# A change to a kernel

A Trainium2 kernel in raw Bass. Each change is traced through the code before it is run; then its result is given, and at the end why.

## The inputs

From the reference program:

~~~python
D_MODEL = 1024
BATCH = 1
SEQ = 128
DEPTH = 4
DEC_BATCH = 1
DEC_SEQ = 128
PAST_LEN = 128
GRID_W = 64
N_MIXERS = 4
N_LAYERS_FOURIER = (DEPTH + 3) // 4
N_LAYERS_NA = (DEPTH + 2) // 4
N_LAYERS_GMLP = (DEPTH + 1) // 4
N_LAYERS_SSD = DEPTH // 4
N_MOD = 6
EPS = 1e-6
NEG_INF = -1e30
FNET_GROUPS = 8
FNET_GROUP_DIM = D_MODEL // FNET_GROUPS
NA_HEADS = 16
NA_HEAD_DIM = D_MODEL // NA_HEADS
NA_WIN_ROWS_MAX = 8
NA_WIN_COLS = 16
NA_COL_BLOCK = 16
NA_COL_BAND = NA_COL_BLOCK + NA_WIN_COLS
CTX_Q_BLOCK = 128
GMLP_CHUNK = 128
GMLP_DFF = 2 * D_MODEL
GMLP_GROUPS = 8
GMLP_GROUP_DIM = GMLP_DFF // GMLP_GROUPS
SSD_D_INNER = 2 * D_MODEL
SSD_HEAD_DIM = 64
SSD_HEADS = SSD_D_INNER // SSD_HEAD_DIM
SSD_GROUPS = 8
SSD_STATE = 128
SSD_CONV = 4
SSD_CHUNK = 128
SSD_CONV_DIM = SSD_D_INNER + 2 * SSD_GROUPS * SSD_STATE
SSD_PROJ = SSD_D_INNER + SSD_CONV_DIM + 2 * SSD_HEADS
MOE_GROUPS = 4
MOE_EXPERTS_PER_GROUP = 4
MOE_EXPERTS = MOE_GROUPS * MOE_EXPERTS_PER_GROUP
~~~

The reference program's inputs, by name, type and shape:

~~~text
x_prompt: float32 [1, 128, 1024]
x_sample: float32 [1, 128, 1024]
cache_k: float32 [1, 1, 16, 128, 64]
cache_v: float32 [1, 1, 16, 128, 64]
state_ssm_fwd: float32 [1, 1, 32, 64, 128]
state_ssm_bwd: float32 [1, 1, 32, 64, 128]
c: float32 [1, 1024]
c_ctx: float32 [1024]
ada_w: float32 [4, 1024, 6144]
ada_b: float32 [4, 6144]
norm1_g: float32 [4, 1024]
norm2_g: float32 [4, 1024]
final_g: float32 [1024]
fnet_w_o: float32 [1, 1024, 1024]
na_w_qkv: float32 [1, 1024, 3072]
na_w_o: float32 [1, 1024, 1024]
na_rpb: float32 [1, 16, 15, 31]
gmlp_w_in: float32 [1, 1024, 4096]
gmlp_g_v: float32 [1, 2048]
gmlp_w_s: float32 [1, 8, 128, 128]
gmlp_b_s: float32 [1, 8, 128]
gmlp_w_out: float32 [1, 2048, 1024]
ssd_w_in: float32 [1, 1024, 6208]
ssd_conv_w: float32 [1, 4, 4096]
ssd_conv_b: float32 [1, 4096]
ssd_a_log: float32 [1, 2, 32]
ssd_dt_bias: float32 [1, 2, 32]
ssd_d_skip: float32 [1, 32]
ssd_g_norm: float32 [1, 2048]
ssd_w_out: float32 [1, 2048, 1024]
moe_w_gr: float32 [4, 1024, 4]
moe_b_gr: float32 [4, 4]
moe_w_er: float32 [4, 1024, 16]
moe_b_er: float32 [4, 16]
moe_w_gate: float32 [4, 16, 1024, 512]
moe_w_up: float32 [4, 16, 1024, 512]
moe_w_down: float32 [4, 16, 512, 1024]
~~~

## The kernel

This version passes the check below. Parts that the changes do not touch are left out, as marked.

~~~python
import numpy as np
import concourse.bass as bass
from concourse import mybir
from contextlib import ExitStack
FP32 = mybir.dt.float32
ALU = mybir.AluOpType
ACT = mybir.ActivationFunctionType
AX = mybir.AxisListType
P = 128
D = 1024
DC = D // P
S = 2
# ... lines 13 to 15 left out
RING = 4
SLOT_COLS = 512
# ... lines 18 to 26 left out
HPG = 4
# ... lines 28 to 31 left out
CAP = 64
SLOTS = 2 * CAP
LOGITS = 32
PAIRS = E // 2
GATHERS = 4 * (PAIRS - 1)
MERGES = 2 * (PAIRS - 1)
ROUNDS = 3
ROUND_COLS = NMOD * D // ROUNDS
QUARTERS = 4
def ada_names(l, rounds=range(ROUNDS)):
# ... lines 42 to 53 stand in the diff
    for j, m in enumerate(mains):
        out += [m] + after.get(j, [])
# ... lines 56 to 63 stand in the diff
for _x in range(PAIRS):
    MOE += [f"G{_x}.0", f"G{_x}.1", f"U{_x}.0", f"U{_x}.1"]
    if _x:
        MOE += [f"D{_x - 1}.0", f"D{_x - 1}.1"]
MOE += [f"D{PAIRS - 1}.0", f"D{PAIRS - 1}.1"]
LOADS = [(n, w) for n in range(DEPTH) for w in MIX[n] + MOE]
AT = {nw: k for k, nw in enumerate(LOADS)}
LAST = PAIRS - 1
def issued(n):
# ... lines 73 to 79 stand in the diff
def places():
    room, before, use = [None] * len(LOADS), [None] * len(LOADS), [0] * len(LOADS)
    last, uses, entered = {}, [0] * (RING + 3), set()
    for k in ISSUE:
        n, w = LOADS[k]
        expert = w[0] in "GUD" and "." in w
        start = AT[n, "G0.0"]
        if n and w in ("G0.0", "G0.1"):
# ... lines 88 to 101 stand in the diff
        room[k], before[k], use[k] = b, last.get(b), uses[b]
        last[b] = k
        uses[b] += 1
    return room, before, use
ROOM, BEFORE, USE = places()
FIRST_IN = {(b, n): min((i for i, k in enumerate(ISSUE) if ROOM[k] == b and LOADS[k][0] == n), default=None)
            for b in range(RING, RING + 3) for n in range(DEPTH)}
VECS = [("g1", DEPTH * DC), ("g2", DEPTH * DC), ("ada_b", DEPTH * NMOD * DC), ("cond", DC * S),
        ("gv", GDFF // P), ("gn", 2 * D // P), ("conv_w", 4 * XBC // P), ("conv_b", XBC // P)]
# ... lines 111 to 117 left out
def build(nc, a, o):
    ctx = ExitStack()
    with ctx:
# ... lines 121 to 124 left out
        ring = sb("ring", [P, RING, DC * SLOT_COLS])
        hid = sb("hid", [P, S, D])
        xn = sb("xn", [P, S, D])
        at = sb("at", [P, DC, T])
        gate = sb("gate", [P, 2, S, D])
        acc = sb("acc", [P, S, D])
# ... lines 131 to 134 left out
        adarow = sb("adarow", [P, SLOT_COLS])
        gaterow = sb("gaterow", [P, SLOT_COLS])
# ... lines 137 to 144 left out
        outtmp = sb("outtmp", [P, 2, SLOT_COLS])
# ... lines 146 to 151 left out
        of_late = ctx.enter_context(nc.sbuf_tensor("of_late", [P, 2, CAP], mybir.dt.int32))
# ... lines 153 to 159 left out
        def carve(at0, *shape):
# ... lines 161 to 165 left out
            elif len(shape) == 3:
# ... lines 167 to 172 left out
        ysb = carve(3328, 2, D)
        sgl = carve(5376, 1, FF)
        actv = carve(5888, 1, FF)
        squares = [carve(10240, 1, D), carve(5376, 1, D)]
        actT = carve(6400, 2, FF // P, P)
        vactT = adarow[:, :].rearrange("p (c n) -> p c n", c=FF // P)
        finalg = carve(0, 1, D)
        routers = carve(3072, 1, DEPTH * (DC + 1) * NR)
        rooms = [ring[:, i, :] for i in range(RING)] + [arena[:, 7424:11520], arena[:, 11520:15616]]
# ... lines 182 to 185 left out
        vtok = carve(4096, S, D)
        kcT = carve(6144, DC, P)
        vctx = carve(7168, 1, D)
# ... lines 189 to 201 left out
        zs = carve(8192, S, 2 * D)
# ... lines 203 to 220 left out
        gate_rows = nc.dram_tensor("gate_rows", (DEPTH, 2, S, D), FP32, kind="Internal").ap()
        psum = ctx.enter_context(nc.psum_tensor("psum", [P, 8, 512], FP32))
        ps = [psum[:, i, :] for i in range(8)]
        def bank(i, *shape):
# ... lines 225 to 227 left out
            elif len(shape) == 3:
# ... lines 229 to 235 left out
        def slot(k):
            return rooms[ROOM[k]].rearrange("p (c n) -> p c n", c=DC)
        spill_w = [gate[:, 0, :, :].rearrange("p s n -> p (s n)"), acc[:, :, :].rearrange("p s n -> p (s n)")]
        def slot_rows(k):
            return rooms[ROOM[k]].rearrange("p (c n) -> p c n", c=2)
        def slot_half(k, c, h):
            half = spill_w[h] if ROOM[k] == RING + 2 else rooms[ROOM[k]][:, h * 2048:(h + 1) * 2048]
            return half.rearrange("p (c n) -> p c n", c=c)
        full = [sem(f"ring_full{i}") for i in range(RING + 3)]
        slot_done = sem("slot_done")
# ... lines 246 to 251 left out
        ada_mm, ada_ev = sem("ada_mm"), sem("ada_ev")
        turn_mm, mod_ready = sem("turn_mm"), sem("mod_ready")
# ... lines 254 to 299 left out
        def row_bank(x, i):
            return {LAST - 1: (4, 5, 0, 1), LAST: (2, 3, 4, 5)}.get(x, (6, 7, 1, 2))[i]
        def block_of(w, rows0, cols):
            return w[rows0:rows0 + D, cols].rearrange("(c p) n -> p c n", p=P)
        ctx.enter_context(nc.allow_non_contiguous_dma("small constants, weight blocks by rows"))
        block = ctx.enter_context(nc.Block())
        @block.sync
        def _(sp):
            def room_free(k):
                n = LOADS[k][0]
                if BEFORE[k] is not None:
                    sp.wait_ge(slot_done, BEFORE[k] + 1)
                if ROOM[k] >= RING and ISSUE[FIRST_IN[ROOM[k], n]] == k:
                    if ROOM[k] == RING + 2:
                        sp.wait_ge(h_ready, 8 * n + 4)
                    elif n == 1:
                        sp.wait_ge(ot_ready, S * DC)
                    elif n == 2:
                        sp.wait_ge(sp_ev, SG)
                    elif n == 3:
                        sp.wait_ge(yt_mm, S * SG)
                        sp.wait_ge(ysq, S)
            def load(k, dst, src):
                room_free(k)
                sp.dma_start(dst, src).then_inc(full[ROOM[k]], 16)
            def dense_of(n, w):
                kind, j = w[0], int(w[1:]) if w != "DT" else 0
                if kind == "O":
                    if n == 0:
                        return block_of(a["fnet_w_o"][0], 0, slice(j * SLOT_COLS, (j + 1) * SLOT_COLS))
                    if n == 1:
                        return block_of(a["na_w_o"][0], 0, slice(j * SLOT_COLS, (j + 1) * SLOT_COLS))
                    w_out = a["gmlp_w_out"] if n == 2 else a["ssd_w_out"]
                    return block_of(w_out[0], j % 2 * D, slice(j // 2 * SLOT_COLS, (j // 2 + 1) * SLOT_COLS))
                src, j = {"Q": (a["na_w_qkv"], j), "I": (a["gmlp_w_in"], j), "X": (a["ssd_w_in"], 4 + j), "Z": (a["ssd_w_in"], j)}[kind]
                return block_of(src[0], 0, slice(j * SLOT_COLS, (j + 1) * SLOT_COLS))
            sp.dma_start(vecs[:, :], a["vecs"]).then_inc(vecs_in, 16)
            for k in ISSUE:
                n, w = LOADS[k]
                l = LAYERS[n]
                if k == 1:
                    sp.dma_start(mats[:, :, :], a["mats"]).then_inc(mats_in, 16)
                if k == AT[0, "A0.2.0"]:
                    sp.dma_start(routers[:, 0, 0:128], a["wgr"].rearrange("p l c e -> p (l c e)")).then_inc(consts_in, 16)
                    sp.dma_start(routers[:, 0, 128:640], a["wer"].rearrange("p l c e -> p (l c e)")).then_inc(consts_in, 16)
                    sp.dma_start(routers[:, 0, 640:656], a["moe_b_gr"].rearrange("l e -> (l e)").partition_broadcast(P)).then_inc(consts_in, 16)
                    sp.dma_start(routers[:, 0, 656:720], a["moe_b_er"].rearrange("l e -> (l e)").partition_broadcast(P)).then_inc(consts_in, 16)
                if k == 2:
                    sp.dma_start(hid[:, 0, :], a["x_prompt"][0]).then_inc(x_in, 16)
                    sp.dma_start(hid[:, 1, :], a["x_sample"][0]).then_inc(x_in, 16)
                if "." not in w:
                    if w == "DT":
                        load(k, slot(k)[:, :, 0:64], block_of(a["ssd_w_in"][0], 0, slice(2 * D + XBC, 2 * D + XBC + 64)))
                    else:
                        load(k, slot(k), dense_of(n, w))
                elif w[0] == "A":
                    la, r, q = (int(x) for x in w[1:].split("."))
                    rows = a["ada_w"][la].rearrange("(c p) n -> p c n", p=P)
                    load(k, slot_rows(k), rows[:, 2 * q:2 * q + 2, r * ROUND_COLS:(r + 1) * ROUND_COLS])
                else:
# ... lines 360 to 372 stand in the diff
                    with sp.If(flag > 0):
                        sp.wait_ge(v_go, 1 * n + 1)
                        with sp.Fori(0, E) as e:
                            for q, wn in enumerate(("moe_w_gate", "moe_w_up", "moe_w_down")):
                                if q == 0:
                                    sp.wait_ge(v_y, e * 2 + (33 * n + 1))
                                else:
                                    sp.wait_ge(v_gu, e * 2 + (33 * n + 1 + q))
                                rows = a[wn][l].rearrange("e (c p) n -> e p c n", p=P)[bass.ds(e, 1)]
                                for h in range(2):
                                    c = 4 if q < 2 else 2
                                    dst = spill_w[h].rearrange("p (c n) -> p c n", c=c)
                                    src = rows[:, :, c * h:c * h + c, :].rearrange("o p c n -> p (o c) n")
                                    sp.dma_start(dst, src).then_inc(v_w, 16)
                    with sp.Else():
                        sp.sem_inc(v_w, 96 * E)
        @block.gpsimd
        def _(pool):
# ... lines 391 to 481 left out
            pool.wait_ge(slot_done, AT[DEPTH - 1, f"U{LAST - 1}.1"] + 1)
# ... lines 483 to 493 left out
        def _(pe):
            def arrive(k):
                pe.wait_ge(full[ROOM[k]], (32 if ROOM[k] == RING + 2 else 16) * (USE[k] + 1))
# ... lines 497 to 501 left out
            def dense_tok(k, s, dst, src=at, c0=0, nk=DC, start=True, stop=True, cols=SLOT_COLS, wc0=0):
# ... lines 503 to 515 left out
            def map_part(n, s, j, kk, src, halves):
                k = AT[n, f"O{j * halves + kk}"]
                arrive(k)
                if n == 2 and s == 0:
                    pe.wait_ge(sp_ev, SG // 2 * (kk + 1))
                last = dense_tok(k, s, ps[out_bank(n, j, s)][:, :], src, kk * DC, DC, kk == 0, kk == halves - 1)
                if s:
                    last.then_inc(slot_done, 1)
                elif kk == halves - 1:
# ... lines 525 to 537 stand in the diff
                                     half == 0, half == 1, wc0=half * DC // 2)
                    if half == 0:
                        ada_turned(0, 2)
                last.then_inc(slot_done, 1)
            def scan_map(n, s, j, q):
                k = AT[n, f"O{2 * j + q // 2}"]
                arrive(k)
# ... lines 545 to 547 left out
                if s and q % 2:
                    last.then_inc(slot_done, 1)
            def ada_slot(n, w):
                l, r, q = (int(x) for x in w[1:].split("."))
                k = AT[n, w]
                arrive(k)
                if q == 0 and 3 * l + r:
                    pe.wait_ge(ada_ev, 3 * l + r)
                for c in range(2):
                    for g in range(4):
                        last = nc.tensor.matmul(ps[7][32 * g:32 * g + 32, :], condp[:, 2 * q + c, :],
                                                slot_rows(k)[:, c, g * SLOT_COLS:(g + 1) * SLOT_COLS],
                                                start=(q == 0 and c == 0), stop=False)
                last.then_inc(slot_done, 1)
                if q == QUARTERS - 1:
                    for m in range(4):
                        for g in range(4):
                            hh, i = divmod(l * NMOD * DC + r * 16 + g * 4 + m, 96)
                            last = nc.tensor.matmul(ps[7][32 * g:32 * g + 32, m * P:(m + 1) * P],
                                                    mats[0:96, MAT_AT["ident"], i:i + 1].to_broadcast([96, 32]),
                                                    biasT[0:96, hh, :], start=False, stop=(m == 3))
                    last.then_inc(ada_mm, 1)
            def ada_turned(l, r):
                pe.wait_ge(ada_ev, 3 * l + r + 1)
                if 3 * l + r:
                    pe.wait_ge(mod_ready, 3 * l + r)
                r0, r1 = ((0, P), (64, P), (0, 64))[r]
                g0, g1 = r0 // 32, r1 // 32
                chosen = mats[r0:r1, MAT_AT["ident"], :].rearrange("p (g i) -> p g i", g=4)[:, g0:g1, 0:S]
                turned = bank(6, NMOD * DC, S)[:, r * 16:(r + 1) * 16, :].rearrange("p (g m) s -> p g m s", g=4)
                for m in range(4):
                    last = nc.tensor.matmul(turned[:, g0:g1, m, :], adarow[r0:r1, m * P:(m + 1) * P], chosen, start=True, stop=True)
                last.then_inc(turn_mm, 1)
            def ada_after(n, j):
                if j in TURNED[n]:
                    ada_turned(*TURNED[n][j])
                for w in late_ada(n)[1].get(j, []):
                    ada_slot(n, w)
# ... lines 586 to 592 left out
            def norm_transposes(n, which):
                for s in range(S):
                    stream_turned(n, which, s)
                    if n == 1:
                        if s == 0:
                            ada_slot(1, "A1.0.3")
                        else:
                            ada_turned(1, 0)
                    elif n and which == 0:
                        for w in late_ada(n)[0][s + 1:s + 2]:
                            ada_slot(n, w)
# ... lines 604 to 627 left out
            for n, l in enumerate(LAYERS):
                if n == 0:
                    for q in range(QUARTERS):
                        ada_slot(0, f"A0.0.{q}")
                    ada_turned(0, 0)
                elif n == 1:
                    for q in range(3):
                        ada_slot(1, f"A1.0.{q}")
                else:
                    ada_slot(n, late_ada(n)[0][0])
# ... lines 638 to 640 left out
                if l == 0:
# ... lines 642 to 657 left out
                            nc.tensor.matmul(dst, src[:, gi, 0, :], mat("seq_c"), start=True, stop=False)
                            last = nc.tensor.matmul(dst, src[:, gi, 1, :], mat("seq_ns"), start=False, stop=True)
                        last.then_inc(f2_mm, 1)
                    for u in range(9):
                        if u < 8:
# ... lines 663 to 671 stand in the diff
                    for j in range(6):
                        k = AT[n, f"Q{j}"]
                        arrive(k)
                        if j < 4:
                            for mh in range(2):
# ... lines 677 to 681 left out
                                last.then_inc(slot_done if mh else qk_mm, 1)
                        else:
                            for s in range(S):
                                b = 2 * (j - 4) + s
                                pe.wait_ge(qk_ev, 5 + b)
                                last = dense_tok(k, s, ps[b][:, :])
                                last.then_inc(slot_done if s else v_mm, 1)
                        ada_after(n, j)
                    pe.wait_ge(mod_ready, 3 * (n + 1))
                    for h in range(2):
# ... lines 692 to 698 stand in the diff
                    def scores(u):
                        s, j = divmod(u, DC)
                        if u >= 2:
                            pe.wait_ge(e_ready, u - 1)
                        dst = psum[:, 2 * (u % 2):2 * (u % 2) + 2, :]
# ... lines 704 to 730 left out
                                last = nc.tensor.matmul(dst, vctx[:, 0, cols], pT[:, 2 * hh + 1, :], start=False, stop=True)
                        last.then_inc(av_mm, 1)
                    U = S * DC
                    for i in range(U + 3):
                        if i < U:
# ... lines 736 to 743 stand in the diff
                    map_part(n, 0, 0, 0, oT, 1)
                    map_part(n, 0, 1, 0, oT, 1)
                    map_part(n, 1, 0, 0, oT, 1)
                    stream_turned(n, 1, 0)
                    map_part(n, 1, 1, 0, oT, 1)
                elif l == 2:
                    for i, j in enumerate(V_FIRST):
                        k = AT[n, f"I{j}"]
                        arrive(k)
                        for x in range(2):
# ... lines 754 to 761 left out
                            last.then_inc(slot_done if x else m_mm, 1)
# ... lines 763 to 765 left out
                    for g in range(SG):
# ... lines 767 to 769 left out
                            pe.wait_ge(m_ev, 13 + g)
                        for ci in range(2):
                            for s in range(S):
                                c = 2 * g + ci
# ... lines 774 to 780 stand in the diff
                    for j in range(2):
                        if j:
                            stream_turned(n, 1, 0)
                        for kk in range(2):
                            map_part(n, 1, j, kk, uT, 2)
                else:
                    k = AT[n, "DT"]
                    arrive(k)
                    for s in range(S):
                        last = dense_tok(k, s, ps[4][:, s * 64:(s + 1) * 64], cols=64)
                    last.then_inc(slot_done, 1)
                    for j in range(8):
                        k = AT[n, f"X{j}"]
                        arrive(k)
                        for x in range(2):
# ... lines 796 to 800 left out
                            last.then_inc(slot_done if x else x_mm, 1)
# ... lines 802 to 815 left out
                    k_z = AT[n, "Z0"]
                    def z_half(j, s, half, dst):
                        last = dense_tok(k_z + j, s, dst, c0=half * DC // 2, wc0=half * DC // 2, nk=DC // 2,
                                         start=(half == 0), stop=(half == 1))
                        if half:
                            last.then_inc(slot_done if s else z_mm, 1)
                    arrive(k_z)
                    for s in range(S):
                        pe.wait_ge(x_cv, 13 + s)
                        for half in range(2):
                            z_half(0, s, half, ps[s][:, :])
                    pe.wait_ge(x_act, 16)
                    pe.wait_ge(mod_ready, 3 * (n + 1))
# ... lines 829 to 863 left out
                    for i in range(S * SG + 1):
                        if i + 1 < S * SG:
                            group_inputs(i + 1)
                        if 1 <= i <= 12:
                            e = (i - 1) // 2
                            s, j = divmod(e, 3)
                            if i % 2:
                                arrive(k_z + j + 1)
# ... lines 872 to 891 left out
                            stream_turned(n, 1, 0)
                        for q in range(4):
                            scan_map(n, 1, j, q)
                if n == 0:
# ... lines 896 to 907 stand in the diff
                nc.tensor.matmul(of_pos[:, 1, :], mat("t_lt"), sel16[:, 1, :], start=True, stop=False)
                nc.tensor.matmul(of_pos[:, 1, :], mat("ones"), sel16[:, 0, :], start=False, stop=True)
                nc.tensor.matmul(of_pos[:, 2, :], mat("ones"), sel16[:, 0, :], start=True, stop=True)
                nc.tensor.matmul(of_pos[:, 3, :], mat("ones"), sel16[:, 0, :], start=True, stop=False)
# ... lines 912 to 931 left out
                def gather(x, t):
# ... lines 933 to 940 left out
                        for cc in range(4):
                            c = 4 * t + cc
                            last = nc.tensor.transpose(bank(4 + s, 4, P)[:, cc, :], xn[:, s, c * P:(c + 1) * P], onehot[:, s, :])
                        last.then_inc(xg_mm, 1)
# ... lines 945 to 953 stand in the diff
                            pe.wait_ge(xg_ev, 2 * PAIRS * n + h + 1)
# ... lines 955 to 963 stand in the diff
                def up_product(x):
                    pe.wait_ge(act_ready, PAIRS * n + x)
                    if x >= 2:
                        pe.wait_ge(out_scaled, 4 * (PAIRS * n + x - 2) + 3)
# ... lines 968 to 974 left out
                        last = nc.tensor.transpose(bank(2, 4, P)[:, c, :], actv[:, 0, c * P:(c + 1) * P], mat("ident"))
                    last.then_inc(actT_mm, 1)
                def down_product(x, between=None):
                    pe.wait_ge(actT_ev, PAIRS * n + x + 1)
# ... lines 979 to 996 stand in the diff
                    pe.wait_ge(gt_ev, G + 1)
                    pe.wait_ge(actT_ev, min(G + 2, PAIRS * (n + 1)))
                    if x >= LAST - 1:
                        pe.wait_ge(xg_ev, 2 * PAIRS * (n + 1))
# ... lines 1001 to 1003 left out
                    for i in range(4):
                        s, j = divmod(i, 2)
                        nc.tensor.matmul(ps[row_bank(x, i)][:, :], ghT[:, x % 3, s * P:(s + 1) * P], ysb[:, x % 2, j * SLOT_COLS:(j + 1) * SLOT_COLS],
                                         start=True, stop=True).then_inc(out_mm, 1)
                def spilled():
                    pe.wait_ge(actT_ev, PAIRS * n + LAST + 1)
                    pe.wait_ge(y_ev, PAIRS * n + LAST)
                    pe.wait_ge(out_scaled, 4 * (PAIRS * n + LAST))
# ... lines 1012 to 1014 left out
                    with pe.Fori(0, E) as e:
# ... lines 1016 to 1023 left out
                        for s in range(S):
# ... lines 1025 to 1031 left out
                            for j in range(2):
                                for c in range(FF // P):
                                    last = nc.tensor.matmul(ps[6 + j][:, :], vactT[:, c, :],
                                                            spill_w[c // 2].rearrange("p (c n) -> p c n", c=2)[:, c % 2, j * SLOT_COLS:(j + 1) * SLOT_COLS],
                                                            start=(c == 0), stop=(c == FF // P - 1))
                            last.then_inc(v_y, 1)
                    pe.wait_ge(v_added, 33 * n + 2 * E + 1)
                pe.wait_ge(tok_ev, 4 * (n + 1))
                gather_first()
                for x in range(PAIRS):
# ... lines 1042 to 1052 stand in the diff
                        gather(x + 1, 1)
                    if x == LAST:
                        pe.wait_ge(ov_known, n + 1)
                        flag = pe.value_load(ovi[0:1, 0:1], min_val=0, max_val=1)
                        with pe.If(flag > 0):
# ... lines 1058 to 1062 left out
                down_product(LAST)
                scatter(LAST)
        @block.scalar
        def _(act):
# ... lines 1067 to 1072 left out
            def ada_evicted(l, r):
                act.wait_ge(ada_mm, 3 * l + r + 1)
                if 3 * l + r:
                    act.wait_ge(turn_mm, 3 * l + r)
                if r == 0:
                    A(adarow[:, :], ps[7][:, :], ACT.Copy).then_inc(ada_ev, 1)
                elif r == 1:
                    if l:
                        act.wait_ge(gate_saved, 64 * (l - 1) + 32)
                    A(gaterow[0:64, :], ps[7][0:64, :], ACT.Copy)
                    A(adarow[64:P, :], ps[7][64:P, :], ACT.Copy).then_inc(ada_ev, 1)
                else:
                    if l:
                        act.wait_ge(gate_saved, 64 * l)
                    A(adarow[0:64, :], ps[7][0:64, :], ACT.Copy)
                    A(gaterow[64:P, :], ps[7][64:P, :], ACT.Copy).then_inc(ada_ev, 1)
            def late_evicted(n, j):
                if j in EVICTED[n]:
                    ada_evicted(*EVICTED[n][j])
# ... lines 1092 to 1120 left out
            for n, l in enumerate(LAYERS):
                norm_stats(n, 0)
                if n < 2:
                    ada_evicted(n, 0)
                norm_scaled(n, 0)
                if l == 0:
# ... lines 1127 to 1131 left out
                    ada_evicted(0, 1)
                elif l == 1:
                    for u in range(8):
                        j, mh = divmod(u, 2)
                        if mh:
                            act.wait_ge(slot_done, AT[n, f"Q{j}"] + 1)
                        else:
                            act.wait_ge(qk_mm, j + 1)
                        if u < 4:
                            A(qT[:, 2 * u:2 * u + 2, :], bank(u % 4, 2, T), ACT.Copy, scale=HD ** -0.5).then_inc(qk_ev, 1)
                        else:
# ... lines 1143 to 1149 stand in the diff
                            w = P * (1 + i // DC)
                            act.wait_ge(nm_ready, i + 1)
                            if i >= 3:
                                act.wait_ge(t_mm, i - 2)
                            for hh in range(2):
# ... lines 1155 to 1164 left out
                elif l == 2:
                    for u in range(16):
                        i, x = divmod(u, 2)
                        j = V_FIRST[i]
                        if x:
                            act.wait_ge(slot_done, AT[n, f"I{j}"] + 1)
# ... lines 1171 to 1187 left out
                else:
# ... lines 1189 to 1195 left out
                    for u in range(17):
                        if u < 16:
                            j, x = divmod(u, 2)
                            if x:
                                act.wait_ge(slot_done, AT[n, f"X{j}"] + 1)
# ... lines 1201 to 1217 left out
                    def gate_z(j, s, src):
                        if s:
                            act.wait_ge(slot_done, AT[n, f"Z{j}"] + 1)
# ... lines 1221 to 1276 left out
                for s in range(S):
                    stream_stats(n, 1, s)
                    if n == 0 and s == 0:
                        ada_evicted(0, 2)
# ... lines 1281 to 1299 left out
                def y_evicted(x):
                    act.wait_ge(slot_done, AT[n, f"D{x}.1"] + 1)
                    A(ysb[:, x % 2, :].rearrange("p (j n) -> p j n", j=2), psum[:, 6:8, :], ACT.Copy).then_inc(y_ev, 1)
                def spilled():
                    with act.Fori(0, E) as e:
                        for s in range(S):
                            act.wait_ge(v_gu, e * 2 + (33 * n + 2))
                            act.wait_ge(v_act, e * 2 + (33 * n + s + 1))
                            A(sgl[:, 0, :], ps[s][:, :], ACT.Silu).then_inc(v_sg, 1)
# ... lines 1309 to 1314 stand in the diff
                    A(sgl[:, 0, :], ps[0][:, :], ACT.Silu).then_inc(sg_ready, 1)
                    if x == 0:
                        gathered(1, 0)
                    act.wait_ge(actT_mm, PAIRS * n + x + 1)
                    A(actT[:, x % 2, :, :], bank(2, 4, P), ACT.Copy).then_inc(actT_ev, 1)
                    if x:
                        y_evicted(x - 1)
                        if x < LAST:
                            gathered(x + 1, 0)
                    if x < LAST:
                        gathered(x + 1, 1)
                    if x == LAST:
# ... lines 1327 to 1336 left out
        def _(dve):
# ... lines 1338 to 1350 left out
            def norm_root(t, s):
                dve.wait_ge(sq_done, S * t + s + 1)
                root_input(s, 2 + s, D, var_ready)
# ... lines 1354 to 1373 left out
            def modulation(l, r):
                modt = modts[l % 2]
                dve.wait_ge(turn_mm, 3 * l + r + 1)
                if r == 0 and l >= 2:
                    dve.wait_ge(at_act, S * 2 * (l - 1))
                cols = (slice(0, 16), slice(24, 32), slice(32, 40))[r]
                V.tensor_copy(modt[:, cols, :], bank(6, NMOD * DC, S)[:, cols, :]).then_inc(mod_ready, 1)
                if r != 1:
                    w = r // 2
                    dve.wait_ge(mod_ready, 3 * l + r + 1)
                    g = vec("g1" if w == 0 else "g2")[:, l * DC:(l + 1) * DC]
                    V.scalar_tensor_tensor(gscs[l % 2][:, w, :, :], modt[:, (3 * w + 1) * DC:(3 * w + 2) * DC, :], 1.0,
                                           g.unsqueeze(2).to_broadcast([P, DC, S]), ALU.add, ALU.mult).then_inc(gsc_ready, 1)
            def add_mixer(n, k_last):
                t = 2 * n + 1
                for i in range(2 * S):
                    s, j = divmod(i, 2)
                    if s:
                        dve.wait_ge(slot_done, k_last[j] + 1)
# ... lines 1393 to 1404 left out
                    if i == 2:
                        if n == 0:
                            modulation(0, 2)
# ... lines 1408 to 1459 left out
            def spill_known(n):
                link(V.scalar_tensor_tensor(wspill[:, :, :], place[:, :, :], float(CAP), w16[:, :, :], ALU.is_gt, ALU.mult))
                link(V.tensor_scalar(spilt[:, 0:E], posr[:, S + 1, :], float(CAP), None, ALU.is_gt))
                link(V.tensor_reduce(spilt[:, E:E + 1], spilt[:, 0:E], AX.X, ALU.max))
                V.tensor_copy(ovi[:, :], spilt[:, E:E + 1]).then_inc(ov_known, 1)
            def onehot_first(n):
# ... lines 1466 to 1468 left out
                shape = [P, S, 2, CAP]
                heads = lambda v: v.rearrange("p s (e j) -> p s e j", e=2)
                of_pair = lambda v: v.rearrange("p s (e x) -> p s e x", e=2)[:, :, :, 0:1].to_broadcast(shape)
                slots = mats[:, MAT_AT["iota"], 1:CAP + 1].unsqueeze(1).unsqueeze(1).to_broadcast(shape)
# ... lines 1473 to 1477 left out
            def permutations(n):
# ... lines 1479 to 1481 left out
                link(V.tensor_scalar(taken[:, 1:S + 1, :], posr[:, S:S + 2, :], float(CAP), None, ALU.min))
                link(V.tensor_scalar(before, posr[:, 0:S, :], float(CAP), None, ALU.min))
                link(V.tensor_tensor(before, before, taken[:, 0:S, :], ALU.subtract))
                link(V.tensor_tensor(count, taken[:, 1:S + 1, :], taken[:, 0:S, :], ALU.subtract))
                link(V.scalar_tensor_tensor(kept, posr[:, 0:S, :], float(CAP), sel16[:, :, :], ALU.is_lt, ALU.mult))
# ... lines 1487 to 1493 left out
                link(V.scalar_tensor_tensor(v, v, float(CAP), of_half(count, 1), ALU.is_ge, ALU.mult))
# ... lines 1495 to 1498 left out
                link(V.scalar_tensor_tensor(at_b, of_half(posr[:, 0:S, :], 1), float(CAP), of_half(kept, 1), ALU.add, ALU.mult))
# ... lines 1500 to 1513 left out
            def merged(n, x, t):
                if t == 0:
                    starts = taken[:, 1, :].rearrange("p (e x) -> p e x", e=2)[:, :, x:x + 1].to_broadcast([P, 2, CAP])
                    link(V.tensor_tensor(of_late[:, :, :], mats[:, MAT_AT["iota"], 0:CAP].unsqueeze(1).to_broadcast([P, 2, CAP]), starts, ALU.is_ge))
# ... lines 1518 to 1522 left out
            for n, l in enumerate(LAYERS):
                if n == 0:
# ... lines 1525 to 1532 left out
                    modulation(0, 0)
                if n == 1:
                    modulation(1, 0)
                for s in range(S):
                    stream_modulated(n, 0, s)
                if l == 0:
# ... lines 1539 to 1548 left out
                    modulation(0, 1)
                    add_mixer(n, [AT[n, "O0"], AT[n, "O1"]])
                elif l == 1:
                    dve.wait_ge(small_in[1], 48)
                    link(V.tensor_tensor(rpb, rpb, mat("na_mask").unsqueeze(1).to_broadcast([P, HEADS, P]), ALU.add))
                    modulation(n, 1)
                    modulation(n, 2)
                    for j in range(2):
                        for s in range(S):
                            if s:
                                dve.wait_ge(slot_done, AT[n, f"Q{4 + j}"] + 1)
                            else:
                                dve.wait_ge(v_mm, j + 1)
                            V.tensor_copy(vtok[:, s, j * 512:(j + 1) * 512], ps[2 * j + s][:, :]).then_inc(v_ev, 1)
# ... lines 1563 to 1569 stand in the diff
                            s, j = divmod(i, DC)
                            dve.wait_ge(s_mm, i + 1)
                            sc = psum[:, 2 * (i % 2):2 * (i % 2) + 2, 0:P * (1 + s)]
                            if s:
                                link(V.tensor_tensor(sc[:, :, 0:P], sc[:, :, 0:P], rpb[:, 2 * j:2 * j + 2, :], ALU.add))
# ... lines 1575 to 1588 left out
                    add_mixer(n, [AT[n, "O0"], AT[n, "O1"]])
                elif l == 2:
                    modulation(n, 1)
                    modulation(n, 2)
                    for s in range(S):
                        dve.wait_ge(vsq, s + 1)
                        root_input(6 + s, 8 + s, GDFF, vvar)
# ... lines 1596 to 1602 stand in the diff
                        dve.wait_ge(sp_mm, g + 1)
                        for ci in range(2):
                            c = 2 * g + ci
                            link(V.scalar_tensor_tensor(
                                gt[:, ci, :].rearrange("p (s t) -> p s t", s=S),
# ... lines 1608 to 1611 left out
                    add_mixer(n, [AT[n, "O1"], AT[n, "O3"]])
                else:
                    dve.wait_ge(slot_done, AT[n, "DT"] + 1)
# ... lines 1615 to 1635 left out
                    for u in range(16):
                        if u in (2, 6):
                            modulation(n, u // 4 + 1)
# ... lines 1639 to 1659 left out
                    def group_operands(u):
# ... lines 1661 to 1664 left out
                        rows = (ttri2 if u % 2 else ttri).rearrange("p d (h l) -> p d h l", h=HPG)
                        for h in range(HPG):
                            hh = g * HPG + h
                            last = V.scalar_tensor_tensor(segs[:, u % 2, h * P:(h + 1) * P], rows[:, 0, h, :], adt[:, s, hh:hh + 1], rows[:, 1, h, :],
# ... lines 1669 to 1697 left out
                    def y_root_input(s):
                        dve.wait_ge(ysq, s + 1)
                        root_input(12 + s, 14 + s, 2 * D, yvar)
# ... lines 1701 to 1708 left out
                    add_mixer(n, [AT[n, "O1"], AT[n, "O3"]])
# ... lines 1710 to 1715 left out
                def activated(x):
                    dve.wait_ge(sg_ready, PAIRS * n + x + 1)
                    dve.wait_ge(slot_done, AT[n, f"U{x}.1"] + 1)
# ... lines 1719 to 1723 left out
                def add_rows(x, i):
# ... lines 1725 to 1730 left out
                    if x:
                        dve.wait_ge(out_added, 4 * (LAST * n + x - 1) + i + 1)
                    last = V.tensor_tensor(hid[:, s, cols], hid[:, s, cols], outtmp[:, j, :], ALU.add)
                    last.then_inc(h_ready if x == LAST else out_added, 1)
                def spilled():
                    V.memset(stat[:, 28:29], 0.0).then_inc(v_go, 1)
                    dve.wait_ge(out_added, 4 * LAST * (n + 1))
# ... lines 1738 to 1751 left out
                            dve.wait_ge(v_scaled, e * 4 + (64 * n + 2 * s + 2))
                            V.tensor_tensor(hid[:, s, :], hid[:, s, :], outtmp[:, :, :].rearrange("p j n -> p (j n)"), ALU.add)\
                                .then_inc(v_added, 1)
                    dve.wait_ge(v_added, 33 * n + 2 * E + 1)
                dve.wait_ge(gate_in, 16 * (2 * n + 2))
# ... lines 1757 to 1762 stand in the diff
                        for i in range(3):
                            add_rows(x - 1, i)
                    if x < LAST:
                        merged(n, x + 1, 1)
# ... lines 1767 to 1770 left out
                    if x == LAST:
# ... lines 1772 to 1781 left out
                add_rows(LAST, 0)
                add_rows(LAST, 1)
                norm_root(t, 0)
                add_rows(LAST, 2)
                dve.wait_ge(h_ready, 8 * n + 6)
                norm_scale(t, 0)
                add_rows(LAST, 3)
# ... lines 1789 to 1794 left out
_OUTS = [("y_prompt", (1, P, D)), ("y_sample", (1, P, D)),
# ... lines 1796 to 1810 left out
def lay_out(x):
# ... lines 1812 to 1827 left out
    arrays["h0T"] = np.ascontiguousarray(
        np.stack([x["state_ssm_fwd"][0, 0].reshape(2 * D, P).T, x["state_ssm_bwd"][0, 0].reshape(2 * D, P).T], 1))
# ... lines 1830 to 1841 left out
~~~

## The check

Each version is built for the chip and then run in the instruction-level simulator with its race detector on. The run must end, and the outputs must be finite and agree with the reference within bounds. A version can fail by a data race, a semaphore race, a deadlock, NaN or inf, wrong values, a read of memory that it has not written, or a refusal by the build. The simulator fills memory that was never written with NaN and refuses most reads of bytes that still belong to an earlier tile. The race detector takes semaphore waits and drains, with what follows from them, as order. Queue order serves between TensorE's matmuls and transposes, except in the row-tile case below; on another engine it does not order a compute instruction's write after an earlier compute instruction's read, whatever the distance. It also counts as data races, when nothing orders them, two engines on one PSUM bank and 32-partition quadrant, reads included; two matmuls from different row tiles of one tiling mode into one bank and quadrant; and two Pool instructions in which different Q7 cores both read or both write the same 16 partitions, the cores being counted from each operand's start partition. A wait on an engine's compute instruction covers its earlier compute instructions. Most reads of SBUF or PSUM bytes last written under another tensor's name are refused, padding included.

## Change 1, to the kernel above

~~~diff
--- before.py
+++ after.py
@@ -42,12 +42,12 @@
     return [f"A{l}.{r}.{q}" for r in rounds for q in range(QUARTERS)]
 V_FIRST = (4, 5, 6, 7, 0, 1, 2, 3)
 def late_ada(n):
-    rest, after = ada_names(n, (1, 2)), ada_names(n + 1, (0,)) if n < 3 else []
+    rest = ada_names(n, (1, 2))
     if n == 1:
-        return [], {0: rest[0:2], 1: rest[2:4], 2: rest[4:6], 3: rest[6:8], 4: after[0:2], 5: after[2:4]}
-    return rest[:3], {0: rest[3:4], 1: rest[4:6], 2: rest[6:8], 3: after[0:2], 4: after[2:4]}
-EVICTED = {1: {1: (1, 1), 3: (1, 2)}, 2: {0: (2, 1), 2: (2, 2), 4: (3, 0)}, 3: {0: (3, 1), 2: (3, 2)}}
-TURNED = {1: {2: (1, 1), 4: (1, 2)}, 2: {1: (2, 1), 3: (2, 2), 5: (3, 0)}, 3: {1: (3, 1), 3: (3, 2)}}
+        return [], {0: rest[0:2], 1: rest[2:4], 2: rest[4:6], 3: rest[6:8]}
+    return rest[:3], {0: rest[3:4], 1: rest[4:6], 2: rest[6:8]}
+EVICTED = {1: {1: (1, 1), 3: (1, 2)}, 2: {0: (2, 1), 2: (2, 2)}, 3: {0: (3, 1), 2: (3, 2)}}
+TURNED = {1: {2: (1, 1), 4: (1, 2)}, 2: {1: (2, 1), 3: (2, 2)}, 3: {1: (3, 1), 3: (3, 2)}}
 def mixed(n, mains, lead=()):
     head, after = late_ada(n)
     out = list(head) + list(lead)
@@ -56,8 +56,8 @@
     return out
 MIX = [
     ada_names(0, (0, 1)) + ["A0.2.0", "A0.2.1", "A0.2.2", "O0", "A0.2.3", "O1"],
-    ada_names(1, (0,)) + mixed(1, [f"Q{j}" for j in range(6)]) + ["O0", "O1"],
-    mixed(2, [f"I{j}" for j in V_FIRST]) + [f"O{j}" for j in range(4)],
+    ada_names(1, (0,)) + mixed(1, [f"Q{j}" for j in range(6)]) + ["O0", "O1"] + ada_names(2, (0,)),
+    mixed(2, [f"I{j}" for j in V_FIRST]) + [f"O{j}" for j in range(4)] + ada_names(3, (0,)),
     mixed(3, [f"X{j}" for j in range(8)], ["DT"]) + [f"Z{j}" for j in range(4)] + [f"O{j}" for j in range(4)],
 ]
 MOE = []
@@ -73,7 +73,9 @@
     if n == 0:
         return ada_names(0, (0,)) + ["O0", "O1"] + ada_names(0, (1, 2)) + MOE
     if n == 1:
-        return MIX[1] + ["U0.0", "U0.1", "G0.0", "G0.1"] + MOE[4:]
+        return MIX[1][:-4] + ["A2.0.0", "A2.0.1", "G0.0", "G0.1", "A2.0.2", "A2.0.3"] + MOE[2:]
+    if n == 2:
+        return MIX[2][:-4] + ["G0.0", "G0.1"] + MIX[2][-4:] + MOE[2:]
     return MIX[n] + MOE
 ISSUE = [AT[_n, _w] for _n in range(DEPTH) for _w in issued(_n)]
 assert sorted(ISSUE) == list(range(len(LOADS)))
@@ -88,14 +90,13 @@
             b = RING + int(w[-1])
         else:
             may = list(range(RING))
-            first_up = n == 1 and w in ("U0.0", "U0.1")
-            if n == 0 or expert and not first_up:
+            if n == 0 or expert:
                 may += [RING, RING + 1]
-            if expert and not first_up and not w.startswith(f"D{LAST}"):
+            if expert and not w.startswith(f"D{LAST}"):
                 may += [RING + 2]
             def age(b):
                 if b == RING + 2 and (n, b) not in entered:
-                    return AT[n, MIX[n][-1]] + 0.5
+                    return AT[n, {0: "A0.2.3", 1: "A2.0.1", 2: "O3", 3: "O3"}[n]] + 0.5
                 return last.get(b, -1)
             b = min(may, key=age)
         entered.add((n, b))
@@ -360,13 +361,15 @@
                     x, e = (int(v) for v in w[1:].split("."))
                     c = 2 if w[0] == "D" else 4
                     rows = a[{"G": "moe_w_gate", "U": "moe_w_up", "D": "moe_w_down"}[w[0]]][l].rearrange("e (p c) n -> p e c n", p=P)
-                    half = rows.rearrange("p (e x) c n -> p x e c n", e=2)[:, x, :, c * e:c * e + c, :]
-                    if ROOM[k] == RING + 2:
+                    if w[0] == "D" and x == LAST:
+                        half = rows.rearrange("p (e x) c n -> p x e c n", e=2)[:, x, :, c * e:c * e + c, :]
+                        load(k, rooms[ROOM[k]].rearrange("p (e c n) -> p e c n", e=2, c=c), half)
+                    elif ROOM[k] == RING + 2:
                         room_free(k)
                         for h in range(2):
-                            sp.dma_start(slot_half(k, c, h), half[:, h, :, :]).then_inc(full[RING + 2], 16)
+                            sp.dma_start(slot_half(k, c, h), rows[:, x + PAIRS * e, c * h:c * h + c, :]).then_inc(full[RING + 2], 16)
                     else:
-                        load(k, rooms[ROOM[k]].rearrange("p (e c n) -> p e c n", e=2, c=c), half)
+                        load(k, rooms[ROOM[k]].rearrange("p (c n) -> p c n", c=2 * c), rows[:, x + PAIRS * e, :, :])
                 if w == f"D{LAST}.1":
                     sp.wait_ge(ov_known, n + 1)
                     flag = sp.value_load(ovi[0:1, 0:1], min_val=0, max_val=1)
@@ -525,13 +528,13 @@
                     last.then_inc(o_mm, 1)
             def first_map():
                 map_part(0, 0, 0, 0, ft, 1)
-                ada_slot(0, "A0.2.0")
+                for q in range(QUARTERS):
+                    ada_slot(0, f"A0.1.{q}")
                 map_part(0, 0, 1, 0, ft, 1)
                 ada_turned(0, 1)
-                ada_slot(0, "A0.2.1")
-                ada_slot(0, "A0.2.2")
                 map_part(0, 1, 0, 0, ft, 1)
-                ada_slot(0, "A0.2.3")
+                for q in range(QUARTERS):
+                    ada_slot(0, f"A0.2.{q}")
                 stream_turned(0, 1, 0)
                 for half in range(2):
                     last = dense_tok(AT[0, "O1"], 1, ps[out_bank(0, 1, 1)][:, :], ft, half * DC // 2, DC // 2,
@@ -663,9 +666,6 @@
                             fourier_rows(u)
                         if u >= 1:
                             fourier_cols(u - 1)
-                        if u in (3, 5, 7):
-                            ada_slot(0, f"A0.1.{(u - 3) // 2}")
-                    ada_slot(0, "A0.1.3")
                     pe.wait_ge(ft_ready, 8)
                     first_map()
                 elif l == 1:
@@ -692,7 +692,6 @@
                         for c in range(4):
                             last = nc.tensor.transpose(bank(4 + h, 4, P)[:, c, :], kT[:, 4 * h + c, 0:P], mat("ident"))
                         last.then_inc(kt_mm, 1)
-                    ada_turned(n + 1, 0)
                     pe.wait_ge(small_in[1], 48)
                     pe.wait_ge(kt_ev, 2)
                     pe.wait_ge(v_ev, 4)
@@ -736,8 +735,6 @@
                             scores(i)
                         if 2 <= i <= U + 1:
                             prob_transposes(i - 2)
-                        if i == 3:
-                            pe.wait_ge(mod_ready, 3 * (n + 1) + 1)
                         if i >= 3:
                             weighted_values(i - 3)
                     pe.wait_ge(ot_ready, U)
@@ -774,7 +771,6 @@
                                 last = nc.tensor.matmul(bank(g % 4, 2, T)[:, ci, s * P:(s + 1) * P],
                                                         vg[:, s, c * P:(c + 1) * P], wsT[:, g, :], start=True, stop=True)
                         last.then_inc(sp_mm, 1)
-                    pe.wait_ge(mod_ready, 3 * (n + 1) + 1)
                     for kk in range(2):
                         for j in range(2):
                             map_part(n, 0, j, kk, uT, 2)
@@ -896,12 +892,18 @@
                     pe.wait_ge(routers_ready, 1)
                     pe.wait_ge(fold_ready, 1)
                 stream_logits(n, 0)
+                if n in (1, 2):
+                    for q in range(2):
+                        ada_slot(n, f"A{n + 1}.0.{q}")
                 stream_folded(n, 0)
                 stream_turned(n, 1, 1)
                 stream_tokens(n, 0)
                 stream_logits(n, 1)
                 stream_folded(n, 1)
                 stream_tokens(n, 1)
+                if n in (1, 2):
+                    for q in range(2, QUARTERS):
+                        ada_slot(n, f"A{n + 1}.0.{q}")
                 pe.wait_ge(sel_ready, n + 1)
                 of_pos = bank(4, S + 2, E)
                 nc.tensor.matmul(of_pos[:, 0, :], mat("t_lt"), sel16[:, 0, :], start=True, stop=True)
@@ -945,9 +947,10 @@
                     if t:
                         turned_weights(x)
                 def pair_rows(x, w, b):
+                    k = AT[n, f"{w}{x}.0"]
+                    arrive(k)
+                    arrive(k + 1)
                     for h in range(2):
-                        k = AT[n, f"{w}{x}.{h}"]
-                        arrive(k)
                         if x:
                             pe.wait_ge(xg_merged, MERGES * n + 2 * (x - 1) + h + 1)
                         else:
@@ -955,9 +958,9 @@
                         for c in range(4):
                             for e in range(2):
                                 rows = xg[:, x % 2, 4 * h + c, e * CAP:(e + 1) * CAP]
-                                last = nc.tensor.matmul(ps[b][e * CAP:(e + 1) * CAP, :], rows, slot_half(k, 4, e)[:, c, :],
+                                last = nc.tensor.matmul(ps[b][e * CAP:(e + 1) * CAP, :], rows, slot_half(k + e, 4, h)[:, c, :],
                                                         start=(h == 0 and c == 0), stop=(h == 1 and c == 3))
-                        last.then_inc(slot_done, 1)
+                    last.then_inc(slot_done, 2)
                 def gate_product(x):
                     pe.wait_ge(sg_ready, PAIRS * n + x)
                     pair_rows(x, "G", 0)
@@ -979,18 +982,26 @@
                     pe.wait_ge(y_ev, PAIRS * n + x)
                     if 2 <= x < LAST:
                         pe.wait_ge(out_scaled, 4 * (PAIRS * n + x - 2) + 2)
+                    k = AT[n, f"D{x}.0"]
+                    arrive(k)
+                    if x < LAST:
+                        arrive(k + 1)
                     for h in range(2):
-                        k = AT[n, f"D{x}.{h}"]
-                        arrive(k)
+                        if h and x == LAST:
+                            arrive(k + 1)
                         if h and between is not None:
                             act_transposes(between)
                         for c in range(2):
                             for j in range(2):
                                 for e in range(2):
+                                    rows = slot_half(k + h, 2, e) if x == LAST else slot_half(k + e, 2, h)
                                     last = nc.tensor.matmul(ps[6 + j][e * CAP:(e + 1) * CAP, :], actT[:, x % 2, 2 * h + c, e * CAP:(e + 1) * CAP],
-                                                            slot_half(k, 2, e)[:, c, j * SLOT_COLS:(j + 1) * SLOT_COLS],
+                                                            rows[:, c, j * SLOT_COLS:(j + 1) * SLOT_COLS],
                                                             start=(h == 0 and c == 0), stop=(h == 1 and c == 1))
-                        last.then_inc(slot_done, 1)
+                        if x == LAST:
+                            last.then_inc(slot_done, 1)
+                    if x < LAST:
+                        last.then_inc(slot_done, 2)
                 def scatter(x):
                     G = PAIRS * n + x
                     pe.wait_ge(y_ev, G + 1)
@@ -1042,11 +1053,15 @@
                     gate_product(x)
                     up_product(x)
                     if x:
+                        if x == 1 and n in (1, 2):
+                            pe.wait_ge(mod_ready, 3 * (n + 1) + 1)
                         down_product(x - 1, x)
                         if x < LAST:
                             gather(x + 1, 0)
                         scatter(x - 1)
                     else:
+                        if n in (1, 2):
+                            ada_turned(n + 1, 0)
                         gather(1, 0)
                         act_transposes(0)
                     if x < LAST:
@@ -1143,7 +1158,6 @@
                             A(kT[:, 2 * u - 8:2 * u - 6, :], bank(u % 4, 2, T), ACT.Copy).then_inc(qk_ev, 1)
                         if mh:
                             late_evicted(n, j)
-                    ada_evicted(n + 1, 0)
                     U = S * DC
                     for i in range(U + 2):
                         if i < U:
@@ -1309,6 +1323,8 @@
                             act.wait_ge(v_t, e * 2 + (33 * n + s + 2))
                             A(vactT[:, :, :], bank(2, 4, P), ACT.Copy).then_inc(v_t_ev, 1)
                 gathered_first()
+                if n in (1, 2):
+                    ada_evicted(n + 1, 0)
                 for x in range(PAIRS):
                     act.wait_ge(slot_done, AT[n, f"G{x}.1"] + 1)
                     act.wait_ge(act_ready, PAIRS * n + x)
@@ -1563,7 +1579,6 @@
                     for h in range(2):
                         dve.wait_ge(kt_mm, h + 1)
                         V.tensor_copy(xn[:, 0, h * 512:(h + 1) * 512], ps[4 + h][:, :]).then_inc(kt_ev, 1)
-                    modulation(n + 1, 0)
                     U = S * DC
                     for i in range(U + 4):
                         if i < U:
@@ -1596,7 +1611,6 @@
                     for s in range(S):
                         dve.wait_ge(vrstd, s + 1)
                         V.tensor_scalar(vg[:, s, :], vg[:, s, :], stat[:, 10 + s:11 + s], None, ALU.mult).then_inc(vn_ready, 1)
-                    modulation(n + 1, 0)
                     dve.wait_ge(small_in[2], 32)
                     gv = vec("gv")
                     for g in range(SG):
@@ -1757,6 +1771,8 @@
                 build_onehot(n, 1)
                 for x in range(PAIRS):
                     activated(x)
+                    if x == 0 and n in (1, 2):
+                        modulation(n + 1, 0)
                     if x < LAST:
                         merged(n, x + 1, 0)
                     if x:
~~~

### Trace

1. Hunks in order.
 - `late_ada`, `EVICTED`, `TURNED`: the r=0 modulation blocks of layers 2 and 3 leave the mixers.
 - `MIX`: `A2.0.*` goes after `O1` in `MIX[1]`, `A3.0.*` after `O3` in `MIX[2]`. `MIX[0]` is context and stays unchanged.
 - `issued`: new issue orders for n=1 and n=2.
 - `places`: the `first_up` case goes, and `age(RING + 2)` changes.
 - SP expert loads: one expert per slot with all its rows, except `D{LAST}`.
 - `first_map`: `A0.1.*` moves in, and all of `A0.2.*` goes after `map_part(0, 1, 0, ...)`.
 - PE: Fourier ada slots, `ada_turned(n + 1, 0)` and the `mod_ready` waits for 3 * (n + 1) + 1 are removed from the mixers.
 - PE: `ada_slot` is added around the token work (bank 7), and `ada_turned` at x=0 (bank 6).
 - `pair_rows` and `down_product`: both slots arrive first, then `slot_done` rises by 2, except for `D{LAST}`.
 - ACT `ada_evicted` and DVE `modulation` move to the expert phase.

2. Ring protocol. Load k waits in `room_free`: `sp.wait_ge(slot_done, BEFORE[k] + 1)`. `BEFORE[k]` is an index into `LOADS`, so `slot_done` must rise in exactly the order of `LOADS`. For n=0 that order is `ada_names(0, (0, 1)) + ["A0.2.0", "A0.2.1", "A0.2.2", "O0", "A0.2.3", "O1"]`. The indices are A0.0.* 0-3, A0.1.* 4-7, A0.2.0 8, A0.2.1 9, A0.2.2 10, O0 11, A0.2.3 12, O1 13, G0.0 14.

3. What order does the new PE queue give? A0.0.0 to A0.0.3 raise `slot_done` to 4. In `first_map`, `map_part(0, 0, 0, ...)` has s=0, and only `if s: last.then_inc(slot_done, 1)` raises it, so it adds nothing. The four A0.1 slots raise it to 8. `map_part(0, 0, 1, ...)` adds nothing. `map_part(0, 1, 0, ...)` has s=1 and raises it to 9, which is O0. A0.2.0 to A0.2.3 then make 10, 11, 12 and 13, and the second half of O1 makes 14.
 The old order ran A0.2.0 (9), A0.2.1 (10), A0.2.2 (11), O0 (12), A0.2.3 (13), O1 (14), which matches `LOADS`. Now value 9 means O0 and 10 means A0.2.0. For indices 8, 9 and 10 the semaphore reaches k+1 one slot too early.

4. Does any load depend on those values? Rooms for n=0 follow `ISSUE`: A0.0.*, O0, O1, A0.1.*, A0.2.*, then MOE. `may` is rooms 0-5 because n == 0.
 - A0.0.0-3 take rooms 0-3, O0 room 4, O1 room 5 (all ages start at -1).
 - For A0.1.0 the ages are 0, 1, 2, 3, 11, 13, so it takes room 0; A0.1.1-3 take rooms 1-3, leaving ages 4, 5, 6, 7.
 - A0.2.0, .1, .2 take rooms 0, 1, 2, and A0.2.3 takes room 3 (age 7 is the least).
 - G0.0 sees ages 8, 9, 10, 12, 11, 13 and, for room 6, 12 + 0.5. It takes room 0 with `BEFORE` = 8.
 - G0.1 takes room 1 with `BEFORE` = 9. The next load takes room 2 with `BEFORE` = 10.
 So G0.0 waits for `slot_done` >= 9 and writes room 0, where A0.2.0 lies.

5. Is there another order between G0.0's DMA and A0.2.0's reader? `room_free` has extra waits only for rooms >= RING, and room 0 is not one. The SP queue before it holds waits for at most `slot_done` 8 (A0.2.3, `BEFORE` = 7). The constant loads add no wait. `slot_done` 9 is posted by the last matmul of `map_part(0, 1, 0, 0, ft, 1)`. The matmuls reading `slot_rows(AT[0, "A0.2.0"])` come after it in the queue, so nothing that G0.0 waits for covers them. G0.0's DMA write of `ring[:, 0, :]` is unordered with those reads.
 G0.1 repeats this: it waits for 10, posted by A0.2.0, while room 1 is still to be read for A0.2.1.

6. Is G0.0 at least ordered after A0.2.0's own load? Before the change `slot_done` 9 came from a matmul behind `arrive(8)`. Now O0's matmul stands before `arrive(8)`, so value 9 carries no knowledge of that DMA's completion. Both DMAs write room 0 from the sync queue. The Trainium skill's page on DMA says that two DMAs through one queue are not ordered, and only the full completion count tells that data has landed. This is a second unordered pair, write against write. It also leaves two loads adding 16 to `full[0]` with the PE's wait for 48 not yet known to be passed, so a semaphore race is a companion of the same fault.

7. Does a deadlock stop the run before G0.0 is issued? O0 and O1 load without a room wait. A0.1.* needs 1 to 4, given by A0.0.*. `ada_slot(0, "A0.1.0")` needs `ada_ev` >= 1, the first eviction. `ada_turned(0, 1)` needs `ada_ev` 2, posted after `ada_mm` 2, with `turn_mm` 1 already there. ACT's `ada_evicted(0, 1)` follows the Fourier lines, some left out, and the PE needs only `ft_ready` before it. A0.2.0-3 need 5 to 8, all reached by A0.1.*. Nothing printed closes a cycle before value 9.
 DVE's wait in `add_mixer` for `AT[0, "O0"] + 1` = 12 is merely later than needed: A0.2.2 gives 12 before `stream_turned(0, 1, 0)` stands in the PE queue.

8. Is the n=1 and n=2 order sound? `MIX[1]` ends O0, O1, A2.0.0-3. The PE consumes O1, then two slots after `stream_logits(n, 0)` and two after `stream_tokens(n, 1)`, then G0. That agrees, and n=2 agrees with A3.0.*. The new `issued` lists are permutations: two of the A2.0 blocks stand on each side of G0.0 and G0.1, and `MOE[2:]` starts at U0.0. The import assertion holds.

9. Expert layout. The slot holds expert `x + PAIRS * e`, 8 chunks of 512, and `slot_half(k + e, 4, h)[:, c, :]` begins at column 2048h + 512c, which is chunk 4h+c. Down slots hold 4 chunks of 1024, and `slot_half(k + e, 2, h)` gives chunk 2h+c. `D{LAST}` keeps the old layout on both sides. `slot_done` rises by 2 at the end (for `D{LAST}` by 1 after each slot), so `G{x}.1`, `U{x}.1` and `D{x}.1` still read AT + 1 correctly. This closes.

10. Moved modulation. Bank 6 receives `ada_turned(n + 1, 0)` at x=0. `down_product(0, 1)`, the next printed user of bank 6, waits for `mod_ready` >= 3(n+1)+1, posted by `modulation(n + 1, 0)` after its copy. In `ada_slot`, q=0 waits for `ada_ev` 3(n+1), reached in mixer n. The banks of `stream_logits` and `stream_folded` are on lines left out, so bank 7 there cannot be judged.

11. Weighing. The consumption order in `first_map` no longer agrees with unchanged `MIX[0]`. The first consequence is G0.0's DMA into room 0, released by O0's increment. It lacks order with A0.2.0's reads and with A0.2.0's load on every schedule, in the first layer. The doubtful count on `full[0]` shares the cause, but that increment comes only at the DMA's completion, after its write has started. Wrong values would need unlucky timing. The forecast is a data race in the weight ring, with a semaphore-race report as the nearest alternative.

Verdict before the run: it fails with a data race (chance of passing: 4 in 100).

### Result

The version failed with a data race.

~~~text
RaceCondition: Single-core race (core 0)
WRITE(ring) without proper synchronization with prior op READ(ring) which is PE instruction #195, but this WRITE is only synchronized with PE instructions through #194. The current op is SDMA packets on HWDGE queue of SP (qSPDynamicHW) engines 0,1,2,3,4,5,6,7,8,9,10,11,12,13,14,15 (#22 on engine 0).
Prior Instruction I-1359 :  PE Matmult wait:S[ada_ev]>=2 out=[dt.float32@psum_set+3584:[[4096, 32], [1, 512]]] in=[dt.float32@ring_set:[[16384, 128], [1, 512]], dt.float32@condT_set:[[256, 128], [1, 32]]] start_tensor_calc=True stop_tensor_calc=False tile_size=(128, 32) tile_position=(0, 0) 
Current Instruction I-83 :  SP DMACopy wait:S[slot_done]>=9 out=[dt.float32@ring_set:[[16384, 128], [1, 4096]]] in=[dt.float32@in_moe_w_gate_set:[[4096, 128], [1, 4096]]] queue=qSPDynamicHW mode=Copy oob_is_err=True cce_op=AluOpType.bypass single_packet=False ant_dge_precooked=True  update:S[ring_full0]+=16
~~~

## Trying a fix

Trace steps 3 to 5 found this fault. `I-83` is the G0.0 load, the write of `ring` released by `slot_done` >= 9, and PE instruction #195 (`I-1359`) is the first A0.2.0 matmul reading room 0. `MIX[0]` must list O0 before all four A0.2 slots, as the changed `first_map` consumes them.

~~~diff
--- before.py
+++ after.py
@@ -56,5 +56,5 @@
     return out
 MIX = [
-    ada_names(0, (0, 1)) + ["A0.2.0", "A0.2.1", "A0.2.2", "O0", "A0.2.3", "O1"],
+    ada_names(0, (0, 1)) + ["O0"] + ada_names(0, (2,)) + ["O1"],
     ada_names(1, (0,)) + mixed(1, [f"Q{j}" for j in range(6)]) + ["O0", "O1"] + ada_names(2, (0,)),
     mixed(2, [f"I{j}" for j in V_FIRST]) + [f"O{j}" for j in range(4)] + ada_names(3, (0,)),
~~~

O0 becomes index 8 and A0.2.0 to A0.2.3 become 9 to 12, so every count names the slot that PE has finished. G0.0 then takes room 4 after O0, and G0.1 takes room 0 only at 10. `add_mixer` now waits for 9, which is O0's own increment. The remaining risk is a fault hidden in later layers: banks 6 and 7 carry moved modulation work beside lines left out. The repaired order itself looks closed, so passing is likelier than not. Chance of passing: 78 in 100.

The patched version passed the check.

The patched version passed, so the order of `MIX[0]` was the whole fault that the check sees; it was not run on a chip. The patch cures the fault and gives up no part of the change. "`MIX[0]` must list O0 before all four A0.2 slots" holds only while the new `first_map` stays: its old order would also agree with the old list, at the price of a part of the change. The forecast's doubt about banks 6 and 7 rested on left-out lines.

## Why change 1 failed

`room_free` waits for `slot_done` >= `BEFORE[k] + 1`, a position in `LOADS`. The kernel's own code sets the rule: this is sound only if the PE has finished slot `BEFORE[k]` whenever the counter reaches that value. Finishing slots in the order of `LOADS` is enough for that. Before the change value 9 was posted by A0.2.0's last matmul, behind that slot's own arrival and reads.

A chip could be harmed too (not run). Matmuls complete in program order, so value 9 says nothing of later reads, and new expert weights may overwrite the modulation weights being read.

The trace in hindsight. The forecast before the run was right, and by the real cause; steps 3 to 5 decided it. Recounted, the ages 8, 9, 10, 12, 11, 13, the wait for 48 on the third use of room 0 and the 12 for `AT[0, "O0"] + 1` hold. Step 2's "must rise in exactly the order of `LOADS`" is stricter than the rule: a slot finished earlier than its place, as O0 was, is safe for the loads and waits that name it. The harm fell on the A0.2 slots that it overtook.

Step 6's second pair, A0.2.0's load against G0.0's, and its count on `full[0]` are not named by the message. The patched version has neither: G0.0 uses room 4 behind O0's arrival, and G0.1 waits for 10, posted behind A0.2.0's arrival. Steps 7 and 10 rested partly on left-out lines; the patched version's pass settles in the simulator step 10's doubt about bank 7, and bears out the new expert layout of step 9.

To carry over. When consumers of a shared weight ring are reordered and loads wait on one counter by list index, recount the counter after each consumer and compare it with the list. Then find the first load that reuses a slot whose reader now comes after that value.
